# A change to a kernel

A Trainium2 kernel in raw Bass. Each change is traced through the code before it is run; then its result is given, and at the end why.

## The inputs

From the reference program:

~~~python
D_MODEL = 1024
BATCH = 1
SEQ = 256
DEPTH = 1
DEC_BATCH = 8
DEC_SEQ = 8
PAST_LEN = 2048
PAGE_SIZE = 128
MIX_WIDTH = D_MODEL
POOL_WIDTH = MIX_WIDTH // 2
GMLP_WIDTH = MIX_WIDTH - POOL_WIDTH
POOL_WINDOWS = (2, 4, 8, 16)
N_POOL_GROUPS = len(POOL_WINDOWS)
POOL_GROUP = POOL_WIDTH // N_POOL_GROUPS
POOL_HIST = max(POOL_WINDOWS) - 1
CHUNK = 128
N_GMLP_HEADS = 4
GMLP_HEAD = GMLP_WIDTH // N_GMLP_HEADS
IN_WIDTH = POOL_WIDTH + 2 * GMLP_WIDTH
N_EXPERT_GROUPS = 4
EXPERTS_PER_GROUP = 8
N_EXPERTS = N_EXPERT_GROUPS * EXPERTS_PER_GROUP
TOP_K_INNER = 2
D_EXPERT = D_MODEL // 2
PLE_DIM = 256
EPS = 1e-6
kernel_name = 'hybrid_pool_gmlp_hmoe_decode_step'
_drawn_inputs = setup_inputs
def setup_inputs(seed: int = 0) -> dict:
    key = jax.random.key(seed)
    ks = jax.random.split(key, 32)
    f = jnp.float32
    nrm = lambda k, shape, s: jax.random.normal(k, shape, f) * s
    gain = lambda k, shape: 1.0 + 0.05 * jax.random.normal(k, shape, f)
    return {
        'x_prompt': nrm(ks[0], (BATCH, SEQ, D_MODEL), 1.0),
        'x_sample': nrm(ks[1], (DEC_BATCH, DEC_SEQ, D_MODEL), 1.0),
        'state_pool': nrm(ks[2], (DEPTH, DEC_BATCH, POOL_HIST, POOL_WIDTH), 0.5),
        'p_prompt': nrm(ks[3], (DEPTH, BATCH, SEQ, PLE_DIM), 1.0),
        'p_sample': nrm(ks[4], (DEPTH, DEC_BATCH, DEC_SEQ, PLE_DIM), 1.0),
        'g_mix': gain(ks[5], (DEPTH, D_MODEL)),
        'w_in': nrm(ks[6], (DEPTH, D_MODEL, IN_WIDTH), D_MODEL ** -0.5),
        'w_pool': nrm(ks[7], (DEPTH, N_POOL_GROUPS, POOL_GROUP, POOL_GROUP), POOL_GROUP ** -0.5),
        'pool_scale': gain(ks[8], (DEPTH, POOL_WIDTH)),
        'g_v': gain(ks[9], (DEPTH, GMLP_WIDTH)),
        'b_v': nrm(ks[10], (DEPTH, GMLP_WIDTH), 0.02),
        'w_spatial': nrm(ks[11], (DEPTH, N_GMLP_HEADS, CHUNK, CHUNK), CHUNK ** -0.5),
        'b_spatial': gain(ks[12], (DEPTH, N_GMLP_HEADS, CHUNK)),
        'w_out': nrm(ks[13], (DEPTH, MIX_WIDTH, D_MODEL), MIX_WIDTH ** -0.5),
        'g_ffn': gain(ks[14], (DEPTH, D_MODEL)),
        'w_rg': nrm(ks[15], (DEPTH, D_MODEL, N_EXPERT_GROUPS), D_MODEL ** -0.5),
        'b_rg': nrm(ks[16], (DEPTH, N_EXPERT_GROUPS), 0.01),
        'w_re': nrm(ks[17], (DEPTH, D_MODEL, N_EXPERTS), D_MODEL ** -0.5),
        'b_re': nrm(ks[18], (DEPTH, N_EXPERTS), 0.01),
        'w_eg': nrm(ks[19], (DEPTH, N_EXPERTS, D_MODEL, D_EXPERT), D_MODEL ** -0.5),
        'w_eu': nrm(ks[20], (DEPTH, N_EXPERTS, D_MODEL, D_EXPERT), D_MODEL ** -0.5),
        'w_ed': nrm(ks[21], (DEPTH, N_EXPERTS, D_EXPERT, D_MODEL), D_EXPERT ** -0.5),
        'w_ple': nrm(ks[22], (DEPTH, PLE_DIM, D_MODEL), PLE_DIM ** -0.5),
        'g_ple': gain(ks[23], (DEPTH, D_MODEL)),
        'w_ple_gate': nrm(ks[24], (DEPTH, D_MODEL, D_MODEL), D_MODEL ** -0.5),
        'g_final': gain(ks[25], (D_MODEL,)),
    }
def setup_inputs(seed=0):
    import zlib
    import numpy as np
    out = dict(_drawn_inputs(seed))
    spreads = {}
    factors = {'b_v': 2.726, 'b_rg': 4.766, 'b_re': 5.126, 'g_ple': 7.73}
    for name, (base, spread) in spreads.items():
        noise = np.random.default_rng([zlib.crc32(name.encode()), seed]).standard_normal(out[name].shape)
        drawn = base * np.exp(spread * noise) if base else spread * noise
        out[name] = __import__('jax').numpy.asarray(drawn.astype(out[name].dtype))
    for name, factor in factors.items():
        out[name] = (out[name] * factor).astype(out[name].dtype)
    return out
~~~

## The kernel

This version passes the check below. Parts that the changes do not touch are left out, as marked.

~~~python
from contextlib import ExitStack
import numpy as np
import concourse.bass as bass
from concourse import mybir
from concourse.alu_op_type import AluOpType as ALU
ACT = mybir.ActivationFunctionType
AX = mybir.AxisListType
F32 = mybir.dt.float32
F32R = mybir.dt.float32r
BF16 = mybir.dt.bfloat16
I32 = mybir.dt.int32
U32 = mybir.dt.uint32
P = 128
D = 1024
KC = D // P
SEQ, DEC_B, DEC_L = 256, 8, 8
NS = DEC_B * DEC_L
NT = SEQ + NS
TILES = 3
ROWS = [P, P, NS]
W = 512
# ... lines 22 to 26 left out
NE = 32
# ... lines 28 to 30 left out
SLOTS = 48
PASSES = -(-NT // SLOTS)
HALF = 64
SPREAD = 3
ODD_END = HALF + SLOTS
PAIRS = NE // 2
RING = 6
BLOCK = 512
MBLOCKS = 8
UBLOCKS = 4
# ... lines 41 to 44 left out
ROUNDS = PAIRS + 1
# ... lines 46 to 58 left out
def build(nc, x_prompt, x_sample, state_pool, p_prompt, p_sample, g_mix, w_in, w_pool, pool_scale,
# ... lines 60 to 63 left out
    with ctx:
        ctx.enter_context(nc.allow_non_contiguous_dma(reason="small transposed weights"))
        def sem(name):
            return ctx.enter_context(nc.semaphore(name))
        hn_rows = nc.dram_tensor("hn_rows", (NT, D), F32, kind="Internal").ap()
# ... lines 69 to 86 left out
        xg = sb("xg", [P, D])
        ident = sb("ident", [P, P])
        fold = sb("fold", [P, SLOTS])
# ... lines 90 to 95 left out
        e_pair = sb("e_pair", [P, PAIRS])
        row_in = sb("row_in", [P, PAIRS + 1], I32)
        row_out = sb("row_out", [P, 2, PAIRS + 1], I32)
        cur = sb("cur", [P, 3], I32)
# ... lines 100 to 116 left out
        with ExitStack() as experts:
# ... lines 118 to 121 left out
            xr = sb("xr", [P, KC, 2, 2, HALF], F32R, experts)
            xz = sb("xz", [P, 2, P], F32, experts)
# ... lines 124 to 126 left out
            sg = sb("sg", [P, 4, SLOTS], F32, experts)
# ... lines 128 to 164 left out
        h_half = xg[0:NS, 0:BLOCK]
# ... lines 166 to 200 left out
        top_u, g_u = take_t(8).bitcast(U32), take_t(8).bitcast(U32)
# ... lines 202 to 205 left out
        r_a, r_b = (em.rearrange("p t e -> p (t e)")[:, n * PAIRS:(n + 1) * PAIRS] for n in range(2))
        taken[0] += taken[0] % 2
        before, ones_b = low_ones[:, 0, :], low_ones[:, 1, :]
        tok_f = cols[:, 68:68 + 2 * TILES].rearrange("p (t c) -> p t c", t=TILES)
        ps = ctx.enter_context(nc.psum_tensor("ps", [P, 8, 512], F32))
        p_gu, p_t, p_y, p_x = ps[:, 0:2, :], ps[:, 2, :], ps[:, 3:5, :], ps[:, 5:7, :]
        p_last = p_x
        IDX, FIRST_IDX, LOGITS, LOGIT_ROWS, PLACES = 7, 4, 6, 7, 5
        p_t = p_t[:, 0:2 * 4 * SLOTS].rearrange("p (g j s) -> p g j s", g=2, j=4)
# ... lines 215 to 218 left out
            return slice(half * NS, half * NS + NS) if t == TILES - 1 else slice(0, P)
        def halves_by_chunk(t):
            order = [(half, k) for half in range(2) for k in range(KC)]
            return sorted(order, key=lambda x: x[1]) if t == TILES - 1 else order
        x_in = [sem(f"x_in{t}") for t in range(TILES)]
        g_row_in, p_in, small_in, row_in_s = sem("g_row_in"), sem("p_in"), sem("small_in"), sem("bias_in")
        setup_in, wpl_in, rt_in = sem("setup_in"), sem("w_pool_in"), sem("w_router_in")
        g_mix_in, g_ffn_in = sem("g_mix_in"), sem("g_ffn_in")
        wv_in, wa_in, wu_in = [sem(f"w_v_in{c}") for c in range(2)], sem("w_a_in"), sem("w_u_in")
        wo_in = [sem(f"w_out_in{c}") for c in range(2)]
        gvb_in, bd_in = sem("gvb_in"), sem("bd_in")
        ple_in, last_in = sem("w_ple_in"), sem("last_half_in")
        raw_in = [sem(f"raw_in{s}") for s in range(RING)]
        second_in = sem("second_in")
        ident_s, const_s, pool_c = sem("ident_ready"), sem("consts_ready"), sem("pool_chain")
        ws_masked, bd_ready = sem("ws_masked"), sem("bd_ready")
        vec_c, pass_c = sem("vector_chain"), sem("pass_chain")
        sq, ms, rt_s = sem("squares_summed"), sem("mean_squares"), sem("roots")
        diag_s, rB_s, rB_f = sem("root_diagonals"), sem("root_rows"), sem("root_rows_copied")
        rt_g = sem("router_weights_gained")
        normed, nT_s, nT_f = sem("rows_normed"), sem("normed_transposed"), sem("transposes_copied")
        pT_s, pT_f, ple_s, ple_f = sem("p_transposed"), sem("pT_copied"), sem("ple_done"), sem("ple_copied")
        ht_s, set_s = sem("hist_in_transposed"), sem("spatial_weights_transposed")
        hist_f, wsp_f = sem("hist_copied"), sem("spatial_weights_copied")
        a_s, a_f, v_s, v_f, u_s, u_m, u_f = (sem(n) for n in (
            "a_done", "a_copied", "v_done", "v_gelu", "u_done", "u_scaled", "u_gelu"))
        v_ms, v_rt, v_n, v_out = sem("v_variance"), sem("v_root"), sem("v_normed"), sem("v_stored")
        hst_s, hst_f, hst_out = sem("hist_transposed"), sem("hist_rows_copied"), sem("hist_stored")
        pooled, pl_s, pl_f = sem("pooled"), sem("pool_mixed"), sem("pool_scaled")
        sp_s, sp_f, wo_s, h_s = sem("spatial_done"), sem("gated"), sem("w_out_done"), sem("h_ready")
        b_in, lg_f, rinv_s = sem("router_bias_in"), sem("logits_read"), sem("inverse_roots")
        wo3_s, hg_row_s = sem("w_out_low_chunks_done"), sem("last_rows_gained")
        hn_out, hist_kept = sem("hn_stored"), sem("hist_kept")
        lg_s, ge_s, e2_s, memb_s, pos_s = (sem(n) for n in (
            "logits_done", "group_exp", "second_exp", "members_ready", "places_done"))
        ex_in, ex2_in = sem("group_shifted"), sem("second_shifted")
        iota_s, sel_r, idx_s, rows_r, most_r = (sem(n) for n in (
            "slot_numbers", "selection_ready", "slots_picked", "slot_rows_ready", "most_ready"))
        pads, turns = sem("pads_zeroed"), sem("pool_turns")
        pass_done, scattered = sem("pass_done"), sem("all_scattered")
        hi_ready, lo_ready, unit_done = sem("hi_ready"), sem("lo_ready"), sem("unit_done")
        gu_copied, t_done, silu_done, h_step, hr_ready = (sem(n) for n in (
            "gate_up_copied", "gate_up_transposed", "silu_done", "hidden_step", "hidden_ready"))
        y_copied, y_added = sem("y_copied"), sem("y_added")
# ... lines 263 to 268 stand in the diff
            "rows_zeroed", "weights_placed", "weights_turned", "weights_copied"))
        half_y, half_a, mixed_s = sem("half_y_copied"), sem("half_y_added"), sem("last_pair_mixed")
        passes_s, more_in, more_s, more_w = (sem(n) for n in (
            "passes_done", "more_rows_in", "more_rows_added", "last_weights_again"))
        turn_again, gain_again, more_c = sem("turned_again"), sem("gained_again"), sem("more_chain")
        moe_in = [[sem(f"moe_in{t}_{c}") for c in range(2)] for t in range(TILES)]
        gate_in, gl_in, gc_in = sem("gate_in"), sem("last_gain_in"), sem("gate_gain_in")
        h2_s, sq2, ms2, rt2, hg_s = (sem(n) for n in (
            "moe_added", "squares2", "mean_squares2", "roots2", "last_gained"))
        tr2, cp2, gt_s, sig_s, h3_s, y_s, out_s = (sem(n) for n in (
            "transposed2", "copied2", "gate_done", "sigmoid_done", "h_final", "y_ready", "y_stored"))
        block = ctx.enter_context(nc.Block())
        def load_busiest(eng):
            eng.wait_ge(most_r, 1)
            return eng.value_load(most[0:1, 0:1], min_val=0, max_val=NT)
        def over_pass(eng, one_pass, before_more, after_more):
            busiest = one_pass(0)
            with eng.If(busiest > SLOTS):
                before_more()
                with eng.Fori(1, PASSES) as q:
                    with eng.If(busiest > q * SLOTS):
                        one_pass(q)
                after_more()
        def over_rounds(eng, q, step):
            step(q * ROUNDS, 0, q, True, False)
            if isinstance(q, int):
                step(q * ROUNDS + 1, 1, q, False, False)
            with eng.Fori(2 if isinstance(q, int) else 1, PAIRS) as i:
                step(q * ROUNDS + i, i, q, False, False)
            busiest = load_busiest(eng) if isinstance(q, int) else None
            step(q * ROUNDS + PAIRS, PAIRS, q, False, True)
            return busiest
        def nothing():
            pass
        def scattered_by(q, m):
            return (m if isinstance(q, int) else m - 1) * 16
        def has(u, first, last):
            down_b = u // 2 == 2
            return down_b if last else not (first and down_b)
        def counted(u, first, last):
            return {(True, False, 3): 3, (False, True, 4): 5, (False, True, 5): 7}.get((first, last, u), 1)
        def wait_for_buffer(eng, n, u, last, size):
            if last:
# ... lines 312 to 316 left out
        def _(sp):
# ... lines 318 to 346 left out
            def load_slots(n, i, slots, last=False):
                for slot in slots:
                    sp.wait_ge(unit_done, (n - 1) * UNITS + 2 * slot + 2)
                    kind, of_b = ((0, 0), (1, 0), (2, -1), (0, 1), (1, 1), (2, 0))[slot]
                    src = expert_w[kind][bass.ds(i * 2 + of_b, 1), :, :].rearrange("o p n -> (o p) n")
                    if last:
                        cut = UBLOCKS * BLOCK
                        sp.dma_start(ring[:, slot, 0:cut], src[:, 0:cut]).then_inc(raw_in[slot], 16)
                        sp.dma_start(ring[:, slot, cut:], src[:, cut:]).then_inc(last_in, 16)
                    else:
                        sp.dma_start(ring[:, slot, :], src).then_inc(raw_in[slot], 16)
# ... lines 358 to 366 left out
            def store_hn(t):
                sp.wait_ge(normed, t + 1)
                sp.dma_start(hn_rows[t * P:t * P + ROWS[t], :], hn_row[t]).then_inc(hn_out, 16)
            def first_pair():
                for slot, tenant, count, kind, e in ((1, v_s, TILES, 1, 0), (0, a_s, NG, 0, 0),
# ... lines 372 to 375 left out
                    if slot == 0:
                        store_mixer()
                        sp.wait_ge(const_s, 3)
                        for rows in (moe_rows, more_rows):
                            sp.dma_start(rows.rearrange("(j p) d -> p j d", p=P),
                                         xg[:, :].unsqueeze(1).to_broadcast([P, 2 * NT // P, D])).then_inc(zeroed, 16)
# ... lines 382 to 386 left out
            def one_pass(q):
# ... lines 388 to 399 left out
                with sp.Fori(2 if isinstance(q, int) else 1, PAIRS - 1) as i:
                    load_slots(n + i, i, (3, 4, 5))
                    load_slots(n + i + 1, i + 1, (0, 1, 2))
                load_slots(n + PAIRS - 1, PAIRS - 1, (3, 4, 5))
                busiest = load_busiest(sp) if isinstance(q, int) else None
                load_slots(n + PAIRS, PAIRS, (2,), last=True)
                if isinstance(q, int):
                    sp.wait_ge(unit_done, UNITS * (PAIRS - 1) + 4)
                    for e in range(2):
                        sp.wait_ge(y_scat[e], 16 * (PAIRS - 1))
# ... lines 410 to 416 left out
            def load_gate(s, done):
                sp.wait_ge(unit_done, UNITS * (PAIRS - 1) + 2 * (3 + s) + 2)
                sp.dma_start(ring[:, 3 + s, :], w_gate_v[:, 4 * D * s:4 * D * (s + 1)]).then_inc(done, 16)
            def load_gain(done):
                sp.wait_ge(unit_done, UNITS * PAIRS)
# ... lines 422 to 445 left out
            for half in range(2):
                cut = slice(half * BLOCK, (half + 1) * BLOCK)
                sp.wait_ge(y_s, TILES + half)
                sp.dma_start(y_rows[LAST_ORDER[-1]][:, cut], ple[:, LAST_ORDER[-1], cut]).then_inc(out_s, 16)
# ... lines 450 to 454 left out
        def _(pool):
# ... lines 456 to 462 left out
                pool.dma_start(bd_raw[DEC_L * b:DEC_L * (b + 1), :, DEC_L * b:DEC_L * (b + 1)],
                               w_spatial[0].rearrange("h t s -> t h s")[0:DEC_L, :, 0:DEC_L]).then_inc(bd_in, 16)
            link(nc.gpsimd.memset(fold[:, :], 0.0))
            for base in (0, -HALF):
                link(nc.gpsimd.affine_select(out=fold[:, :], in_=fold[:, :], compare_op=ALU.not_equal,
                                             fill=1.0, base=base, pattern=[[-1, SLOTS]],
                                             channel_multiplier=1))
            link(nc.gpsimd.memset(xg[:, :], 0.0))
            link(nc.gpsimd.iota(e_row[:, :], [[1, NE]], base=0, channel_multiplier=0,
                                allow_small_or_imprecise_dtypes=True))
            for e in range(2):
                link(nc.gpsimd.iota(e_pair[e * HALF:(e + 1) * HALF, :], [[2, PAIRS]], base=e, channel_multiplier=0,
                                    allow_small_or_imprecise_dtypes=True))
            link(nc.gpsimd.iota(up_n, [[1, 16]], base=1, channel_multiplier=0,
                                allow_small_or_imprecise_dtypes=True))
            nc.gpsimd.memset(row_in[:, :], EMPTY).then_inc(const_s, 1)
            nc.gpsimd.memset(row_out[:, :, :], EMPTY).then_inc(const_s, 1)
            pool.wait_ge(wsp_f, 2)
            nc.gpsimd.affine_select(out=bd, in_=bd, compare_op=ALU.is_ge, fill=0.0, base=0,
                                    pattern=[[0, NG], [1, NS]], channel_multiplier=-1).then_inc(bd_ready, 1)
            nc.gpsimd.affine_select(out=wsT[:, :, :], in_=wsT[:, :, :], compare_op=ALU.is_ge, fill=0.0,
                                    base=0, pattern=[[0, NG], [1, P]],
                                    channel_multiplier=-1).then_inc(ws_masked, 1)
            pool.wait_ge(pooled, NG + 1)
            pool.wait_ge(hst_s, 1)
            link(nc.gpsimd.memset(ones_b, 1.0))
            link(nc.gpsimd.iota(tok_f[:, :, 0], [[0, TILES]], base=0, channel_multiplier=1,
                                allow_small_or_imprecise_dtypes=True))
            link(nc.gpsimd.iota(tok_f[:, :, 1], [[P, TILES]], base=-EMPTY, channel_multiplier=0,
                                allow_small_or_imprecise_dtypes=True))
            link(nc.gpsimd.tensor_copy(tok[:, :, 0:2], tok_f))
            nc.gpsimd.affine_select(out=before, in_=ones_b, compare_op=ALU.is_gt, fill=0.0, base=0,
                                    pattern=[[1, P]], channel_multiplier=-1).then_inc(const_s, 1)
            def slot_numbers():
                nc.gpsimd.iota(slot_no[:, 0:SLOTS], [[1, SLOTS // SPREAD], [SLOTS // SPREAD, SPREAD]], base=0,
                               channel_multiplier=0, allow_small_or_imprecise_dtypes=True)
                nc.gpsimd.memset(slot_no[:, SLOTS:HALF], -NOWHERE).then_inc(iota_s, 1)
            def gather(x, i, q):
                need(pool, x_done, x)
                pool.sem_inc(turns, 1)
                nc.gpsimd.tensor_copy(cur[:, 0:1], row_in[:, bass.ds(i, 1)]).then_inc(cur_in, 1)
                pool.wait_ge(cur_in, q * PAIRS + i)
                pool.sem_inc(turns, 1)
# ... lines 506 to 513 stand in the diff
                copies = 2 * (m if isinstance(q, int) else m - 1)
                for e in range(2):
                    mine = slice(e * HALF, e * HALF + SLOTS)
                    need(pool, y_scat[e], scattered_by(q, m))
                    pool.sem_inc(turns, 1)
                    nc.gpsimd.tensor_copy(cur[0:SLOTS, 1 + e:2 + e],
                                          row_out[0:SLOTS, e, bass.ds(i, 1)]).then_inc(cur_out, 1)
                    pool.wait_ge(cur_out, copies + e + 1)
                    pool.wait_ge(y_added, m * 2 + e + 1)
                    pool.sem_inc(turns, 1)
                    nc.gpsimd.indirect_dma_start(
                        rows, bass.IndirectOffsetOnAxis(cur[0:SLOTS, 1 + e:2 + e].bitcast(U32), 0), yo[mine, :], None,
                        bounds_check=2 * NT - 1, oob_is_err=False).then_inc(y_scat[e], 16)
            def step(n, i, q, first, last):
                if first:
                    pool.wait_ge(rows_r, 2 * q + 2)
                    pool.sem_inc(turns, 1)
                if not last:
                    gather(n + 1, i + 1, q)
                if not first and not (last and isinstance(q, int)):
                    scatter(q, q * PAIRS + i - 1, i - 1)
            def zero(*bufs):
                for buf in bufs:
                    for c in range(buf.shape[1]):
                        last = nc.gpsimd.memset(buf[:, c], 0.0)
                last.then_inc(pads, 1)
            def one_pass(q):
                if isinstance(q, int):
                    t = TILES - 1
                    pool.wait_ge(h_s, TILES)
                    nc.gpsimd.tensor_tensor(hn_by_k[t], h[0:ROWS[t], t, :].rearrange("p (q k) -> p q k", k=KC),
                                            g_row[0:ROWS[t]].rearrange("p (q k) -> p q k", k=KC),
                                            ALU.mult).then_inc(hg_row_s, 1)
                    pool.wait_ge(lg_s, TILES)
                    pool.wait_ge(lg_f, TILES)
                slot_numbers()
                pool.wait_ge(hn_out, 16 * TILES)
                pool.wait_ge(zeroed, 32)
                need(pool, x_done, q * ROUNDS)
                pool.wait_ge(rows_r, 2 * q + 1)
                pool.sem_inc(turns, 1)
                gather_rows()
                if isinstance(q, int):
                    zero(xr[:, :, :, :, SLOTS:HALF].bitcast(F32), xz[:, :, SLOTS:P],
                         h32[:, :, SLOTS:P], hr[:, :, :, SLOTS:HALF].bitcast(F32))
                busiest = over_rounds(pool, q, step)
                for e in range(2):
                    pool.wait_ge(y_scat[e], (q + 1) * (16 * PAIRS) - 16)
# ... lines 562 to 569 left out
        def _(pe):
# ... lines 571 to 736 left out
            def pick_slots(q, n):
                bank, pairs_n = ((FIRST_IDX, 1), (IDX, PAIRS))[n]
                pe.wait_ge(sel_r, 2 * q + n + 1)
                for i in range(pairs_n):
                    for t in range(TILES):
                        both = sel[:, t, 2 * i:2 * i + 2, :].rearrange("p e s -> p (e s)")
                        last = mm(ps[:, bank, 3 * i:3 * i + 3], both, tok[:, t, :],
                                  start=t == 0, stop=t == TILES - 1)
                last.then_inc(idx_s, 1)
            def turn_x(x):
                pe.wait_ge(x_gath, (x + 1) * 16)
                for k in range(KC):
                    last = tr(p_x[:, k // 4, (k % 4) * P:(k % 4) * P + ODD_END],
                              xg[0:ODD_END, k * P:(k + 1) * P])
                last.then_inc(x_done, 1)
            def multiply(n, u, first, last):
                pe.wait_ge(lo_ready, n * UNITS + u + 1)
                slot, e, down = u // 2, u // 6, u % 6 >= 4
                for b in range(UBLOCKS):
                    blk = (u % 2) * UBLOCKS + b
                    if down:
                        out, z = (p_last if last else p_y)[:, blk % 2, :], h32[:, blk // 2, :]
                        parts = hr[:, blk // 2, :, :].rearrange("p a s -> p (a s)")
                        begin, end = blk < 2, blk >= MBLOCKS - 2
                    else:
                        out, z = p_gu[:, slot % 3, :], xz[:, e, :]
                        parts = xr[:, blk, e, :, :].rearrange("p a s -> p (a s)")
                        begin, end = blk == 0, blk == MBLOCKS - 1
                    cut = slice(b * BLOCK, (b + 1) * BLOCK)
                    if b < SPLITS[u % 2]:
                        mm(out, parts, hi(u)[:, cut], start=begin, stop=False)
                        done = mm(out, parts, lo(n, u)[:, cut], start=False, stop=end)
                    else:
                        done = mm(out, z, raw(n, u)[:, cut], start=begin, stop=end)
                done.then_inc(unit_done, counted(u, first, last))
            def turn_hidden(x):
                if isinstance(x, int) and x == 0:
                    pe.wait_ge(ple_f, 6)
                pe.wait_ge(gu_copied, 2 * x + 2)
                need(pe, hr_ready, x)
                for c in range(2):
                    for j in range(4):
                        done = mm(p_t[:, c, j, :], gu[:, c, j, :], fold[:, :], start=True, stop=True)
                done.then_inc(t_done, 1)
            def step(n, i, q, first, last):
# ... lines 782 to 787 stand in the diff
                    if u == 4:
                        pe.wait_ge(hr_ready, x)
                        if not last:
                            pe.wait_ge(y_added, x - 1)
                    if u == 10:
                        turn_x(n + 1)
                        pe.wait_ge(hr_ready, x + 1)
                        need(pe, y_added, x)
                    if isinstance(n, int) and n == 0 and u == 2:
                        turn_weights()
                    if not last and u == 6:
                        turn_hidden(x)
                    multiply(n, u, first, last)
                if not last:
                    turn_hidden(x + 1)
            def one_pass(q):
                pick_slots(q, 0)
                if isinstance(q, int):
                    ple_product(3)
                    ple_product(4)
                    pe.wait_ge(most_r, 1)
                turn_x(q * ROUNDS)
                pick_slots(q, 1)
                if isinstance(q, int):
                    ple_product(5)
                pe.wait_ge(pads, 1)
                busiest = over_rounds(pe, q, step)
                if isinstance(q, int):
                    keep_warm(1, 7)
                    mix_last(0, 0)
                    mix_last(0, 1)
                    mix_last(1, 0)
                    turn_rows(0).then_inc(tr2, 1)
                    mix_last(1, 1)
                    mix_last(2, 0)
                    mix_last(2, 1)
                    pe.wait_ge(gate_in, 32)
                    pe.wait_ge(cp2, 1)
                    gate_products(0, FIRST_GATE).then_inc(gate_begun, 1)
                return busiest
            def turn_weights():
                pe.wait_ge(rows_r, 2)
                pe.wait_ge(comb_r, 1)
# ... lines 831 to 833 left out
            def mix_last(n, half):
                t = LAST_ORDER[n]
                if half == 0:
                    pe.wait_ge(y_added, 2 * PAIRS - 1)
                    pe.wait_ge(half_a, 1)
                else:
                    pe.wait_ge(y_added, 2 * PAIRS)
                mm(ps[0:ROWS[t], 2 * t + half, :], comb[0:ODD_END, t * P:t * P + ROWS[t]],
                   xg[0:ODD_END, half * BLOCK:(half + 1) * BLOCK], start=True, stop=True).then_inc(mixed_s, 1)
# ... lines 843 to 877 left out
        def _(act):
            acti = nc.scalar.activation
            def square(t, r, col, s_sq, junk):
                acti(junk, h[0:r, t, :], ACT.Square,
# ... lines 882 to 884 left out
            acti(stat[0:1, 13, 0:1], stat[0:1, 14, 0:1], ACT.Sqrt)
# ... lines 886 to 889 left out
            acti(stat[:, 2, :], stat[:, 1, :], ACT.Sqrt).then_inc(rt_s, 1)
# ... lines 891 to 895 left out
            for t, r in enumerate(ROWS):
# ... lines 897 to 899 left out
                for half in range(2 if t == TILES - 1 else 1):
                    cut = slice(half * W // 2, half * W // 2 + W // 2) if t == TILES - 1 else slice(0, W)
                    rows_t = at_half(t, half)
                    last = acti(vt[0:r, t, cut], ps[rows_t, t, cut], ACT.Gelu_apprx_tanh,
                                scale=stat[rows_t, 3, t:t + 1])
                last.then_inc(v_f, 1)
                if t == 0:
                    act.wait_ge(rB_s, 1)
                    acti(root_row, ps[:, ROOT_ROW, 0:NT], ACT.Copy).then_inc(rB_f, 1)
            act.wait_ge(set_s, 1)
            acti(wsT[:, :, :], ps[:, 3, :].rearrange("p (h t) -> p h t", h=NG), ACT.Copy).then_inc(wsp_f, 1)
            act.wait_ge(v_ms, 3)
            acti(stat[:, 6, :], stat[:, 5, :], ACT.Sqrt).then_inc(v_rt, 1)
            act.wait_ge(set_s, 2)
            acti(bd, ps[0:NS, 1, 0:NG * NS].rearrange("p (h t) -> p h t", h=NG), ACT.Copy).then_inc(wsp_f, 1)
            def gelu_u(g):
                act.wait_ge(u_m, g + 1)
                acti(mixT[:, NG + g, :], mixT[:, NG + g, :], ACT.Gelu_apprx_tanh).then_inc(u_f, 1)
            for g in range(NG - 1):
                gelu_u(g)
            act.wait_ge(small_in, 16)
            for g in range(NG):
                act.wait_ge(pl_s, g + 1)
                acti(mixT[:, g, :], ps[:, mix_bank[g], 0:NT], ACT.Copy, scale=psc[:, g:g + 1]).then_inc(pl_f, 1)
            gelu_u(NG - 1)
            acti(stat[0:1, 13, 0:1], stat[0:1, 14, 0:1], ACT.Sqrt)
            for t, r in enumerate(ROWS):
                if t == TILES - 1:
                    act.wait_ge(wo_s, TILES)
                    act.wait_ge(zeroed, 32)
                    acti(h_half, ps[at_half(t, 1), h_bank[t] + 1, :], ACT.Copy).then_inc(half_f, 1)
                act.wait_ge(h_s, t + 1)
                square(t, r, 8, sq, ext_flat[0:r, 0:D])
                act.wait_ge(ms, 1 + t + 1)
                acti(stat[0:r, 10, t:t + 1], stat[0:r, 9, t:t + 1], ACT.Sqrt).then_inc(rt_s, 1)
            act.wait_ge(hg_row_s, 1)
            act.wait_ge(rinv_s, 1)
            acti(hn_row[t], hn_row[t], ACT.Copy, scale=stat[0:r, 11, t:t + 1]).then_inc(normed, 1)
            act.wait_ge(ex_in, 1)
            acti(grp_w[:, :, :], grp_x[:, :, :], ACT.Exp).then_inc(ge_s, 1)
            act.wait_ge(ex2_in, 1)
            acti(e_2[:, :, :], m_t[:, :, :], ACT.Exp).then_inc(e2_s, 1)
            def copy_ple(n):
                t, half = n // 2, n % 2
                act.wait_ge(ple_s, n + 1)
                acti(ple[0:ROWS[t], t, half * BLOCK:(half + 1) * BLOCK], ps[0:ROWS[t], ple_bank[n], :],
                     ACT.Copy).then_inc(ple_f, 1)
            def high_x(n):
                act.wait_ge(x_done, n + 1)
                for e in range(2):
                    last = acti(xr[:, :, e, 0, 0:SLOTS],
# ... lines 951 to 956 stand in the diff
                for half in range(2):
                    acti(xg[mine:mine + HALF, half * BLOCK:(half + 1) * BLOCK], y[other:other + HALF, half, :],
                         ACT.Copy).then_inc((half_y, y_copied)[half], 1)
            def copy_y(q, m, e, units, y):
                act.wait_ge(unit_done, units)
                need(act, y_scat[e], scattered_by(q, m))
                mine, other = e * HALF, (1 - e) * HALF
                acti(yo[mine:mine + HALF, :].rearrange("p (b n) -> p b n", b=2),
                     y[other:other + HALF, :, :], ACT.Copy).then_inc(y_copied, 1)
            def high_w(n, i, q, u, first, last):
                if u % 2 == 0:
                    if u == 0 and in_second(n, u):
                        act.wait_ge(second_in, 16)
                    else:
                        other_place = u == 4 or (u == 0 and not (isinstance(n, int) and n == 0))
                        act.wait_ge(raw_in[u // 2], (q * PAIRS + i) * 16 + (0 if other_place else 16))
                elif last:
                    act.wait_ge(last_in, q * 16 + 16)
                wait_for_buffer(act, n, u, last, HI_RING)
                acti(hi(u), raw(n, u)[:, 0:split(u)], ACT.Copy).then_inc(hi_ready, counted(u, first, last))
            def copy_gu(n, x, u):
                c = (u % 6) // 2
                act.wait_ge(unit_done, n * UNITS + u + 1)
                if c == 0:
                    need(act, t_done, x)
                acti(gu[:, c, :, :].rearrange("p j q -> p q j"),
                     p_gu[:, c, :].rearrange("p (q j) -> p q j", j=4), ACT.Copy).then_inc(gu_copied, 1)
            def silu(x):
                act.wait_ge(t_done, x + 1)
                need(act, hr_ready, x)
                acti(sg[:, :, :], p_t[:, 0], ACT.Silu).then_inc(silu_done, 1)
            def step(n, i, q, first, last):
                x = (q * PAIRS + i) * 2
                def high(*units):
                    for u in units:
                        high_w(n, i, q, u, first, last)
                if not (first or last):
                    high(0)
                if not first:
                    copy_gu(n - 1, x - 1, 9)
                if last:
                    high(4, 5)
                if isinstance(n, int) and n == 0:
# ... lines 1000 to 1015 left out
                    acti(comb[:, :], ps[:, IDX, 0:NT], ACT.Copy).then_inc(comb_f, 1)
# ... lines 1017 to 1023 left out
                elif not first:
                    copy_y(q, q * PAIRS + i - 1, 0, (n - 1) * UNITS + 12, p_y)
# ... lines 1026 to 1042 left out
                elif not first:
                    copy_y(q, q * PAIRS + i - 1, 1, n * UNITS + 6, p_last if last else p_y)
# ... lines 1045 to 1057 left out
            for n, t in enumerate(LAST_ORDER):
                r = ROWS[t]
                act.wait_ge(h2_s, n + 1)
                acti(junk2[0:r, t, :], h[0:r, t, :], ACT.Square,
                     accum_out=stat[0:r, 0, t:t + 1]).then_inc(sq2, 1)
                act.wait_ge(ms2, n + 1)
                acti(stat[0:r, 2, t:t + 1], stat[0:r, 1, t:t + 1], ACT.Sqrt).then_inc(rt2, 1)
            def square_half(n, t, half):
                r, cut = ROWS[t], slice(half * BLOCK, (half + 1) * BLOCK)
                act.wait_ge(h3_s, 2 * n + half + 1)
                acti(ext_flat[0:r, cut], h[0:r, t, cut], ACT.Square,
                     accum_out=stat[0:r, 8 + 4 * half, t:t + 1]).then_inc(sq2, 1)
            for n, t in enumerate(LAST_ORDER):
                r = ROWS[t]
                act.wait_ge(scale2, n + 1)
                for half in range(2):
                    act.wait_ge(gt_s, 2 * n + half + 1)
                    rows_t = at_half(t, half)
                    acti(sig[t][0:r, half * BLOCK:(half + 1) * BLOCK], ps[rows_t, 2 * t + half, :], ACT.Sigmoid,
# ... lines 1077 to 1079 left out
                if n < TILES - 1:
                    acti(stat[0:1, 13, t:t + 1], stat[0:1, 14, t:t + 1], ACT.Sqrt)
                    act.wait_ge(h3_s, 2 * n + 2)
                    acti(ext_flat[0:r, 0:D], h[0:r, t, :], ACT.Square,
                         accum_out=stat[0:r, 8, t:t + 1]).then_inc(sq2, 1)
                else:
                    acti(stat[0:1, 13, t:t + 1], stat[0:1, 14, t:t + 1], ACT.Sqrt)
                    square_half(n, t, 1)
                act.wait_ge(ms2, TILES + n + 1)
                acti(stat[0:r, 10, t:t + 1], stat[0:r, 9, t:t + 1], ACT.Sqrt).then_inc(rt2, 1)
        @block.vector
        def _(dve):
# ... lines 1092 to 1102 left out
            for t, r in enumerate(ROWS):
# ... lines 1104 to 1107 left out
                out, src = turned(t, r, 4 + 2 * (t % 2))
                V.tensor_tensor(out, src, g_mix_col.unsqueeze(2).to_broadcast([P, KC, r]), ALU.mult).then_inc(nT_f, 1)
# ... lines 1110 to 1128 left out
            def v_norm(t):
                r = ROWS[t]
                link(V.tensor_scalar(vt[0:r, t, :], vt[0:r, t, :], mv[0:r, t, 0:1], stat[0:r, 7, t:t + 1],
                                     ALU.subtract, ALU.mult))
# ... lines 1133 to 1163 left out
            src = ext
            for w in range(NG):
                d, dst = 1 << w, win[:, w % 2]
                a = 2 * d - 1
                link(V.tensor_tensor(dst[:, w:NG, a:EXT], src[:, w:NG, a:EXT], src[:, w:NG, a - d:EXT - d],
                                     ALU.add))
                src = dst
            def pool_group(g):
                s = win[:, g % 2, g, :]
                V.scalar_tensor_tensor(out=mixT[:, g, 0:SEQ], in0=s[:, HIST:EXT_S], scalar=1.0 / (2 << g),
                                       in1=zp[:, g, :], op0=ALU.mult, op1=ALU.subtract)
                link(V.scalar_tensor_tensor(
                    out=mixT[:, g, SEQ:NT].rearrange("p (b l) -> p b l", b=DEC_B),
                    in0=s[:, EXT_S:EXT].rearrange("p (b n) -> p b n", b=DEC_B)[:, :, HIST:EXT_B],
                    scalar=1.0 / (2 << g), in1=zs[:, g, :, HIST:EXT_B], op0=ALU.mult, op1=ALU.subtract))
                link(V.tensor_tensor(mixT[:, g, 0:16], s[:, HIST:HIST + 16], inv_n[:, g, :], ALU.mult))
                V.tensor_tensor(mixT[:, g, 0:16], mixT[:, g, 0:16], zp[:, g, 0:16],
                                ALU.subtract).then_inc(pooled, 1)
# ... lines 1182 to 1240 left out
            def copy_turned(t):
                dve.wait_ge(nT_s, TILES + t + 1)
                out, src = turned(t, ROWS[t], hn_bank[t])
                V.tensor_copy(out, src).then_inc(nT_f, 1)
# ... lines 1245 to 1285 left out
            V.tensor_tensor(grp_x, grp[:, :, 0:NG], bc(top[:, :, 0:1], NG), ALU.subtract).then_inc(ex_in, 1)
# ... lines 1287 to 1299 left out
            V.tensor_tensor(m_t, top[:, :, 1:2], top[:, :, 0:1], ALU.subtract).then_inc(ex2_in, 1)
# ... lines 1301 to 1319 left out
            def first_slots(q, step):
                dve.wait_ge(iota_s, q + 1)
                step(V.tensor_copy(place_b, place[:, :, :].unsqueeze(3).to_broadcast([P, TILES, NE, 2])))
                choose(0, 1)
                dve.wait_ge(idx_s, 2 * q + 1)
                step(V.tensor_scalar(r_a[:, 0:1], ps[:, FIRST_IDX, 0:1], float(EMPTY), None, ALU.add))
                V.tensor_tensor(cur[:, 0:1], r_a[:, 0:1], ps[:, FIRST_IDX, 1:2], ALU.add).then_inc(rows_r, 1)
            def all_slots(q, step):
                dve.wait_ge(idx_s, 2 * q + 2)
                out = ps[:, IDX, 0:3 * PAIRS].rearrange("p (i c) -> p i c", c=3)
                step(V.tensor_scalar(r_a, out[:, :, 0], float(EMPTY), None, ALU.add))
                step(V.tensor_tensor(r_a, r_a, out[:, :, 1], ALU.add))
                step(V.tensor_tensor(r_b, out[:, :, 2], e_pair[:, :], ALU.is_equal))
                V.tensor_copy(row_in[:, 0:PAIRS], r_a)
                for e in range(2):
                    mine = slice(e * HALF, e * HALF + SLOTS)
                    last = V.scalar_tensor_tensor(out=row_out[0:SLOTS, e, 0:PAIRS], in0=r_b[mine], scalar=float(NT),
                                                  in1=r_a[mine], op0=ALU.mult, op1=ALU.add)
                last.then_inc(rows_r, 1)
            first_slots(0, link)
            link(V.tensor_reduce(m_1[:, 0, :], ps[:, PLACES, TILES * NE:(TILES + 1) * NE], AX.X, ALU.max))
            V.tensor_copy(most[:, :], m_1[:, 0, :]).then_inc(most_r, 1)
            dve.wait_ge(most_r, 1)
            dve.wait_ge(ge_s, 1)
            link(V.tensor_reduce(s_g, grp_w, AX.X, ALU.add))
            dve.wait_ge(e2_s, 1)
            link(V.tensor_scalar(m_1, e_2, 1.0, None, ALU.add))
            link(V.tensor_tensor(m_1, m_1, s_g, ALU.mult))
            link(V.reciprocal(cw[:, 0, :], m_1.rearrange("p t o -> p (t o)")))
            link(V.tensor_tensor(cw[:, 1, :], cw[:, 0, :], e_2.rearrange("p t o -> p (t o)"), ALU.mult))
            def place_weights():
                n = 2 * PAIRS - 2
                for c, (out, one_hot) in enumerate(((both_w, oh1), (part_w, oh2))):
                    last = V.tensor_tensor(out, one_hot[:, :, n:n + 2],
                                           cw[:, c, :].unsqueeze(2).to_broadcast([P, TILES, 2]), ALU.mult)
                link(last)
                link(V.tensor_tensor(both_w, both_w, part_w, ALU.add))
                dve.wait_ge(sel_r, 2)
                for t in range(TILES):
                    last = V.tensor_tensor(comb_t[t].rearrange("p (e s) -> p e s", e=2), sel[:, t, n:n + 2, :],
                                           both_w[:, t, :].unsqueeze(2).to_broadcast([P, 2, HALF]), ALU.mult)
                last.then_inc(comb_r, 1)
            def low_x(x):
                dve.wait_ge(xhi_done, x + 1)
# ... lines 1364 to 1372 stand in the diff
                mine = slice(e * HALF, (e + 1) * HALF)
                y = yo[mine, :].rearrange("p (b n) -> p b n", b=2)
                V.tensor_tensor(y, out[mine, :, :], y, ALU.add).then_inc(y_added, 1)
            def add_last_y(e, out):
                mine = slice(e * HALF, (e + 1) * HALF)
                for half in range(2):
                    cut = slice(half * BLOCK, (half + 1) * BLOCK)
                    if half == 0:
                        dve.wait_ge(half_y, e + 1)
                    else:
                        dve.wait_ge(y_copied, 2 * PAIRS - 1 + e)
                    ins = V.tensor_tensor(xg[mine, cut], out[mine, half, :], xg[mine, cut], ALU.add)
                    if half == 0 and e == 1:
                        ins.then_inc(half_a, 1)
                    elif half == 1:
                        ins.then_inc(y_added, 1)
            def low_w(n, u, first, last):
                dve.wait_ge(hi_ready, n * UNITS + u + 1)
                V.tensor_tensor(lo(n, u), raw(n, u)[:, 0:split(u)], hi(u).bitcast(F32),
                                ALU.subtract).then_inc(lo_ready, counted(u, first, last))
            def hidden(x, units):
                dve.wait_ge(silu_done, x + 1)
                need(dve, unit_done, units)
                V.tensor_tensor(h32[:, :, 0:SLOTS], sg[:, :, :], p_t[:, 1], ALU.mult).then_inc(h_step, 1)
                dve.wait_ge(h_step, x * 2 + 1)
                V.tensor_copy(hr[:, :, 0, 0:SLOTS], h32[:, :, 0:SLOTS]).then_inc(h_step, 1)
                dve.wait_ge(h_step, x * 2 + 2)
                V.tensor_tensor(hr[:, :, 1, 0:SLOTS], h32[:, :, 0:SLOTS],
                                hr[:, :, 0, 0:SLOTS].bitcast(F32), ALU.subtract).then_inc(hr_ready, 1)
            def step(n, i, q, first, last):
                x = (q * PAIRS + i) * 2
                def low(*units):
                    for u in units:
                        low_w(n, u, first, last)
                if isinstance(n, int) and n == 0:
                    dve.wait_ge(v_out, 16)
                    dve.wait_ge(wo_s, 3)
                    dve.wait_ge(normed, 3)
                    choose(1, PAIRS)
                    low(0)
                    low_x(0)
                    low(1)
                    all_slots(0, link)
                    place_weights()
                    low(2)
                elif not last:
                    low(0)
                    low_x(q * PAIRS + i)
# ... lines 1421 to 1446 left out
            def one_pass(q):
                if not isinstance(q, int):
# ... lines 1449 to 1454 left out
                    step_q(V.tensor_scalar(place[:, :, :], place[:, :, :], float(-SLOTS), None, ALU.add))
                    first_slots(q, step_q)
                    choose(1, PAIRS)
# ... lines 1458 to 1480 left out
            def add_mixed_last(n):
                t = LAST_ORDER[n]
                r = ROWS[t]
                for half in range(2):
                    cut = slice(half * BLOCK, (half + 1) * BLOCK)
                    dve.wait_ge(mixed_s, 2 * n + half + 1)
                    last = V.tensor_tensor(h[0:r, t, cut], h[0:r, t, cut], ps[0:r, 2 * t + half, :], ALU.add)
# ... lines 1488 to 1530 left out
            for n, t in enumerate(LAST_ORDER):
                r = ROWS[t]
                for half in range(2):
                    cut = slice(half * BLOCK, (half + 1) * BLOCK)
                    dve.wait_ge(sig_s, 2 * n + half + 1)
                    link(V.tensor_tensor(ple[0:r, t, cut], ple[0:r, t, cut], sig[t][0:r, cut], ALU.mult))
                    V.tensor_tensor(h[0:r, t, cut], h[0:r, t, cut], ple[0:r, t, cut], ALU.add).then_inc(h3_s, 1)
                    if n == TILES - 1:
                        dve.wait_ge(h3_s, 2 * n + half + 1)
                        V.tensor_tensor(ple[:, t, cut], h[:, t, cut], g_last[:, cut], ALU.mult).then_inc(hg_s, 1)
# ... lines 1541 to 1548 left out
                else:
# ... lines 1550 to 1556 left out
                    for half in range(2):
                        cut = slice(half * BLOCK, (half + 1) * BLOCK)
                        V.tensor_scalar(ple[:, t, cut], ple[:, t, cut], stat[:, 11, t:t + 1], None,
# ... lines 1560 to 1579 left out
~~~

## The check

Each version is built for the chip and then run in the instruction-level simulator with its race detector on. The run must end, and the outputs must be finite and agree with the reference within bounds. A version can fail by a data race, a semaphore race, a deadlock, NaN or inf, wrong values, a read of memory that it has not written, or a refusal by the build. The simulator fills memory that was never written with NaN and refuses most reads of bytes that still belong to an earlier tile.

## Change 1, to the kernel above

~~~diff
--- before.py
+++ after.py
@@ -263,6 +263,7 @@
         y_scat = [sem(f"y{e}_scattered") for e in range(2)]
         cur_in, cur_out, x_gath = sem("gather_rows_set"), sem("scatter_rows_set"), sem("x_gathered")
         x_done, xhi_done, xr_ready = sem("x_transposed"), sem("x_high"), sem("x_ready")
+        xz_ready = sem("x_whole_ready")
         scale2, half_f = sem("gate_scale"), sem("half_copied")
         gate_begun = sem("first_gate_chunks_done")
         zeroed, comb_r, comb_s, comb_f = (sem(n) for n in (
@@ -506,8 +507,8 @@
                 gather_rows()
             def gather_rows():
                 nc.gpsimd.indirect_dma_start(
-                    xg[0:ODD_END, :], None, hn_rows,
-                    bass.IndirectOffsetOnAxis(cur[0:ODD_END, 0:1].bitcast(U32), 0),
+                    xg[:, :], None, hn_rows,
+                    bass.IndirectOffsetOnAxis(cur[:, 0:1].bitcast(U32), 0),
                     bounds_check=NT - 1, oob_is_err=False).then_inc(x_gath, 16)
             def scatter(q, m, i):
                 rows = moe_rows if isinstance(q, int) else more_rows
@@ -782,6 +783,7 @@
                 x = (q * PAIRS + i) * 2
                 if not last:
                     pe.wait_ge(xr_ready, q * PAIRS + i + 1)
+                    pe.wait_ge(xz_ready, q * PAIRS + i + 1)
                 for u in range(UNITS):
                     if not has(u, first, last):
                         continue
@@ -951,6 +953,8 @@
                                 p_x.rearrange("p b (k s) -> p (b k) s", s=P)[:, :, e * HALF:e * HALF + SLOTS],
                                 ACT.Copy)
                 last.then_inc(xhi_done, 1)
+                acti(xz[:, :, 0:SLOTS], p_x[:, (KC - 1) // 4, (KC - 1) % 4 * P:].rearrange(
+                    "p (e s) -> p e s", e=2)[:, :, 0:SLOTS], ACT.Copy).then_inc(xz_ready, 1)
             def copy_last_y(e, units, y):
                 act.wait_ge(unit_done, units)
                 mine, other = e * HALF, (1 - e) * HALF
@@ -1364,9 +1368,8 @@
                 src = p_x.rearrange("p b (k s) -> p (b k) s", s=P)
                 for e in range(2):
                     cut = slice(e * HALF, e * HALF + SLOTS)
-                    V.tensor_tensor(xr[:, :, e, 1, 0:SLOTS], src[:, :, cut],
-                                    xr[:, :, e, 0, 0:SLOTS].bitcast(F32), ALU.subtract)
-                    last = V.tensor_copy(xz[:, e, 0:SLOTS], src[:, KC - 1, cut])
+                    last = V.tensor_tensor(xr[:, :, e, 1, 0:SLOTS], src[:, :, cut],
+                                           xr[:, :, e, 0, 0:SLOTS].bitcast(F32), ALU.subtract)
                 last.then_inc(xr_ready, 1)
             def add_y(x, e, out):
                 dve.wait_ge(y_copied, x + 1)
~~~

### Trace

1. The hunks, in order:
 - A new semaphore `xz_ready`.
 - `gather_rows` now targets `xg[:, :]` with offsets `cur[:, 0:1]`: 128 partitions instead of `ODD_END` = 64 + 48 = 112.
 - PE `step` gains `pe.wait_ge(xz_ready, q * PAIRS + i + 1)` next to the `xr_ready` wait.
 - ACT `high_x` gains a Copy from `p_x` (PSUM bank 6, columns 384:512) into `xz[:, :, 0:SLOTS]`, after the instruction carrying `xhi_done`, and increments `xz_ready`.
 - DVE `low_x` loses its two copies into `xz`. Its subtractions remain, and the last carries `xr_ready`.

2. Semaphore count. The printed names, with lists expanded, come to about 157. The overview of the Trainium skill gives 256 per core. Some of those are reserved; one more likely fits.

3. Are offsets 112..127 written and harmless? The first gather's `cur[:, 0:1]` is written by DVE in `first_slots` over all partitions, from `ps[:, FIRST_IDX, 0:1]` and `1:2`. PE fills those with `both` = `sel[:, t, 2*i:2*i+2, :]`, which has 2 x 64 = 128 columns, so partitions 112..127 are defined. They are slots 48..63 of the odd expert. `slot_no[:, SLOTS:HALF]` is `-NOWHERE`, so by the name no place matches and the sum is `EMPTY`; `choose` is left out. Slots 48..63 of the even expert already went through the old gather with the same construction. Later gathers copy `row_in[:, i]`, all partitions; column 16 keeps `EMPTY` from the memset. With `bounds_check=NT - 1, oob_is_err=False` those rows are skipped. Even if a row landed in 112..127, `turn_x` reads only `xg[0:ODD_END]` and `mix_last` does the same. No wrong value arises here.

4. Do other users of xg rows 112..127 race with the wider write? The SP zero stores read all of `xg`, and Pool waits `zeroed, 32` before its first gather. `copy_last_y` writes `xg[64:128]` on ACT after a `unit_done` wait. The last gather of pass 0 (x = 16) was awaited by `turn_x` through `x_gath`, which PE issues at u = 10 of step i = 15, before units 4 and 5 of the last step. The wait therefore covers all 128 partitions. Later passes order rows 64..111 against the same users, and the added 16 rows belong to the same instructions. The left-out lines around `before_more` cannot be checked.

5. Shape and legality of the ACT copy. `(KC - 1) // 4` = 1 and `(KC - 1) % 4 * P` = 384, so the source is bank 6, columns 384..511, split as e = 2, s = 64 and cut to 48. Columns read are 384..431 and 448..495. `turn_x` writes k = 7 at 384..495, so all are written. The old source `src[:, 7, e*64 : e*64+48]` is the same data. Output and input are both [128, 2, 48] fp32, PSUM to SBUF, which ScalarE may do. The values are unchanged.

6. Can the ACT write to `xz` overtake matmuls still reading it? Units 1, 3, 7 and 9 read `xz[:, e, :]`. PE issues `turn_x(n + 1)` at u = 10, after them, and its last transpose increments `x_done`. `high_x` waits `x_done, n + 1`. The Trainium skill on TensorE states that MATMULs start and complete in program order, so the readers have finished. Pool pads `xz[:, :, SLOTS:P]`, disjoint from 0:48, and PE awaits `pads`. This closes.

7. Counts of `xz_ready`. It rises once per `high_x`, exactly as `xhi_done` does. PE asks for 1 at i = 0, 8 at i = 7 and 16 at i = 15 in pass 0, and for 17 at the first step of pass 1. The last step asks for nothing. The existing `xhi_done` waits match that rhythm: `low_x(q * PAIRS + i)` asks for x + 1. Nothing new waits in a ring: ACT's extra copy needs only `x_done`, already met. No deadlock, and a single producer with increments in queue order.

8. PE overwriting `p_x` while ACT still reads it. `turn_x(n + 1)` comes after the step's `xz_ready` wait, so this reader has finished. `p_last = p_x` is written in the last step, later still. This closes too, and it is the reason the added wait protects both buffers.

9. What orders the ACT read of bank 6 against DVE? In `high_x` the two `xr` copies finish and `last.then_inc(xhi_done, 1)` fires. The new Copy stands behind that increment. DVE in `low_x` waits only for `dve.wait_ge(xhi_done, x + 1)` and then reads `src[:, :, cut]`, all eight k, thus banks 5 and 6 on all 128 partitions, twice (e = 0, 1). `xz_ready` is awaited only by PE in the printed lines. So for x = 0, ACT's Copy from bank 6 and DVE's subtractions from banks 5 and 6 are both released by the same event. The same holds at x = 7 and x = 15.
 Could DVE be late enough each time? At x = 0 it runs `low(0)` before `low_x(0)`; that takes no semaphore from the new Copy, so nothing printed forces an order. In either order no semaphore separates the accesses.

10. Is read against read a fault? The bytes are not changed, so an ordinary hazard test finds nothing. The PSUM page of the Trainium skill, however, says two engines on one bank and quadrant at once raise `PSUM_COLLISION`, ScalarE read with VectorE read included, with mostly wrong data for the readers. Bank 6, all four quadrants, is such a pair. In the version before, DVE alone read `p_x` after `xhi_done`, and ACT's reads all came before it, so this exposure is new. The sizes are of the overlapping kind: ACT reads 96 elements per partition, while DVE's first subtraction reads 384, with k = 4..7 in bank 6.

11. Remaining place: removal of the DVE copies. `xr_ready` now sits on the second subtraction. The first is earlier on the same DVE queue, as before, and `xz` is covered by its own semaphore. Nothing else used the removed copies.

12. Weighing. Values, shapes, counts and buffer reuse hold. The widened gather only adds skipped rows. The single fault met is the unordered ACT and DVE access to bank 6 after `xhi_done`, in the first round and in every later one. It is certain as a missing order, and a real overlap is likely. The doubt is whether the check counts two reads of one PSUM bank. The forecast is a PSUM bank conflict reported as a data race.

Verdict before the run: it fails with a data race (chance of passing: 33 in 100).

### Result

The version failed with a data race.

~~~text
PsumBankConflict: PSUM bank conflict (core 0): DVE READ(ps) and the earlier Activation READ(ps) both use PSUM bank 6, partitions 0-31, and nothing orders them: the earlier instruction is Activation instruction #48 and engine DVE is only synchronized with Activation instructions through #47.
Prior Instruction I-2344 : ACT Activation out=[dt.float32@xz_set:[[256, 128], [128, 2], [1, 48]]] in=[dt.float32@ps_set+3456:[[4096, 128], [64, 2], [1, 48]], 0, 1, 0] func=ActivationFunctionType.Copy  update:S[x_whole_ready]++1
Current Instruction I-3153 : DVE TensorTensor wait:S[x_high]>=1 out=[dt.float32r@xr_set+64:[[2048, 128], [256, 8], [1, 48]]] in=[dt.float32@ps_set+2560:[[4096, 128], [128, 8], [1, 48]], dt.float32@xr_set:[[2048, 128], [256, 8], [1, 48]]] op=AluOpType.subtract 
~~~

## Trying a fix

Step 9 found this: Activation #48 is the `xz` Copy (I-2344), behind the `xhi_done` increment; the DVE subtraction (I-3153) waits only for `x_high` >= 1, which covers Activation through #47. Both read bank 6. The Copy must precede that increment; moving it needs no new wait.

~~~diff
--- before.py
+++ after.py
@@ -949,4 +949,6 @@
             def high_x(n):
                 act.wait_ge(x_done, n + 1)
+                acti(xz[:, :, 0:SLOTS], p_x[:, (KC - 1) // 4, (KC - 1) % 4 * P:].rearrange(
+                    "p (e s) -> p e s", e=2)[:, :, 0:SLOTS], ACT.Copy).then_inc(xz_ready, 1)
                 for e in range(2):
                     last = acti(xr[:, :, e, 0, 0:SLOTS],
@@ -954,6 +956,4 @@
                                 ACT.Copy)
                 last.then_inc(xhi_done, 1)
-                acti(xz[:, :, 0:SLOTS], p_x[:, (KC - 1) // 4, (KC - 1) % 4 * P:].rearrange(
-                    "p (e s) -> p e s", e=2)[:, :, 0:SLOTS], ACT.Copy).then_inc(xz_ready, 1)
             def copy_last_y(e, units, y):
                 act.wait_ge(unit_done, units)
~~~

The `xhi_done` increment now stands on the last of three ACT reads of `p_x`, so the DVE subtractions follow all of them in every round. The `x_done` wait still precedes the write to `xz`, and `xz_ready` still rises once per call, so counts and buffer reuse are unchanged. The remaining risk is a fault hidden until now: the wider gather against left-out users of `xg`, or later passes. That risk is small. Chance of passing: 89 in 100.

The patched version passed the check.

The run confirms that the move closes the reported conflict and that nothing else fails under this check; the patched version was not run on a chip. The patch cures the fault and keeps the whole change. DVE's subtractions in `low_x` can no longer start before the `xz` Copy is done, which is the order that was missing. The move was not the only way: a DVE wait for `xz_ready` before the subtractions would order the two reads as well. The printed lines show no second place with this slip.

## Why change 1 failed

The deciding rule is that two engines on one PSUM bank and quadrant need an order, reads included. It comes from the message and from the page that step 10 cites.

Before the change DVE made the `xz` copies itself, and both ACT reads of `p_x` stood at or before the increment that released it.

A chip would be harmed whenever the reads overlap: colliding readers mostly get wrong data. Overlap is likely here, but was not run.

The trace in hindsight. The forecast before the first run was right. Step 9 found the pair and step 10 supplied the rule for two reads.

Step 2 is off in its sum: "come to about 157". The printed names expand to 154 before the change and 155 with `xz_ready`, still under the 256 on the core, of which some are reserved.

The claim about later rounds in steps 9 and 12 leans on the left-out lines that place `high_x` in `step`. The message shows the x = 0 pair only. Step 3 took the unmatched slots 48..63 from the name `NOWHERE`, with `choose` left out.

The first result settles step 12's doubt: the check does count two reads of one bank. The patched version keeps the wider gather and the PE wait, so neither breaks this check.

To carry over. When a PSUM read moves from one engine to another, check that it is ordered against the other engine's accesses to the same bank and quadrant, even if both only read. It may sit before the increment which releases them, or one of the two engines may wait for the other. A semaphore on the new read protects only the engines that wait for it, directly or through a chain of other engines' waits.
